# A change to a kernel

A Trainium2 kernel in raw Bass. Each change is traced through the code before it is run; then its result is given, and at the end why.

## The inputs

From the reference program:

~~~python
D_MODEL = 1024
BATCH = 1
SEQ = 256
DEPTH = 1
D_MIX = D_MODEL
SC_WIDTH = D_MIX // 4
SC_GROUPS = 4
SC_KERNEL = 3
GDN_WIDTH = D_MIX // 2
GDN_HEADS = 4
GDN_HEAD_DIM = GDN_WIDTH // GDN_HEADS
GDN_CONV = 4
GDN_CHUNK = 64
SB_WIDTH = D_MIX - SC_WIDTH - GDN_WIDTH
SB_HEADS = 4
SB_HEAD_DIM = SB_WIDTH // SB_HEADS
SB_BLOCK = 128
D_FF = 256 * ((8 * D_MODEL // 3 + 255) // 256)
FFN_CONV = 3
NORM_EPS = 1e-6
SPLIT_SIZES = (SC_WIDTH, SC_WIDTH, SC_WIDTH,
               GDN_WIDTH, GDN_WIDTH, GDN_WIDTH, GDN_WIDTH, GDN_HEADS, GDN_HEADS,
               SB_WIDTH, SB_WIDTH, SB_WIDTH)
D_IN_PROJ = 3 * SC_WIDTH + 4 * GDN_WIDTH + 2 * GDN_HEADS + 3 * SB_WIDTH
HEAD_DIM = 64
N_DIFF_HEADS = D_MODEL // 256
DIFF_WIDTH = N_DIFF_HEADS * 2 * HEAD_DIM
N_NAT_HEADS = D_MODEL // 128
NAT_WIDTH = N_NAT_HEADS * HEAD_DIM
MIX_WIDTH = DIFF_WIDTH + NAT_WIDTH
GRID_W = 64
NAT_KH_MAX = 8
NAT_KW = 16
Q_BLOCK = 128
N_EXPERTS = 32
TOP_K = 4
D_FF_EXPERT = D_MODEL
MOE_BLOCK = 128
def setup_inputs(seed=0):
    out = dict(first_inputs(seed))
    for name, value in second_inputs(seed + 1).items():
        if name != "x":
            out[name + "_2"] = value
    return out
def setup_inputs(seed=0):
    import zlib
    import numpy as np
    out = dict(_drawn_inputs(seed))
    spreads = {}
    factors = {'g_post_mix_2': 2.681,
     'lam_k2_2': 8.0,
     'g_subln_2': 2.942,
     'nat_rpb_2': 5.052,
     'g_post_ffn_2': 8.0,
     'b1_2': 8.0,
     'b2_2': 8.0}
    for name, (base, spread) in spreads.items():
        noise = np.random.default_rng([zlib.crc32(name.encode()), seed]).standard_normal(out[name].shape)
        drawn = base * np.exp(spread * noise) if base else spread * noise
        out[name] = __import__('jax').numpy.asarray(drawn.astype(out[name].dtype))
    for name, factor in factors.items():
        out[name] = (out[name] * factor).astype(out[name].dtype)
    return out
~~~

## The kernel

This version passes the check below. Parts that the changes do not touch are left out, as marked.

~~~python
from contextlib import ExitStack
import numpy as np
import concourse.bass as bass
from concourse import mybir
F32 = mybir.dt.float32
I32 = mybir.dt.int32
BF16 = mybir.dt.bfloat16
F32R = mybir.dt.float32r
ALU = mybir.AluOpType
ACT = mybir.ActivationFunctionType
AX_X = mybir.AxisListType.X
P = 128
D = 1024
L = 256
KC = D // P
T = L // P
DFF = 2816
NH = 4
M8 = T * NH
GCH = 64
NCH = L // GCH
NE = 32
TOPK = 4
CAP = 32
EPS = 1e-6
BIG = 1.0e30
NPIECE = 4096
PIN, PADA, PMO, PUP, PDN, PIN2, POUT = 7, 12, 2, 11, 6, 6, 2
FIRST = dict(inp=0)
# ... lines 30 to 35 left out
NSTREAM = FIRST["out"] + POUT
NSLOT1, NLOW, NSLOT = 4, 8, 9
NPMAX = 64
CO, _at = {}, 0
for _n, _w in (("ident", P), ("ones", P), ("before", P), ("slot", P), ("row", 64), ("count", NPMAX),
               ("upto", P), ("same", P), ("after", P), ("level", 6 * P), ("dist", 2 * L),
               ("window", 64)):
    CO[_n] = (_at, _w)
    _at += _w
NCONST = _at
VO, _at = {}, 0
for _n, _w in (("norm_mix", 8), ("norm_ffn", 8), ("pre_mix", 8), ("pre_ffn", 8), ("sconv", 6),
               ("gconv", 48), ("gnorm", 1), ("subln", 1), ("lam", 4), ("c", 8), ("ab", 64),
               ("alog", 4), ("dtb", 4), ("brt", NE), ("fconv", PUP * 12), ("router", KC * NE)):
    VO[_n] = (_at, _w)
    _at += _w
NVEC = _at
def first_block_and_moe(nc, consts, vecs, stream, bada, rows, natb, w1, w2, b1, b2, x, out):
    ctx = ExitStack()
    with ctx:
        TOTAL = 53100
        LOW = NLOW * NPIECE
        low = ctx.enter_context(nc.sbuf_tensor("low", [P, LOW], F32))
        high_part = ctx.enter_context(nc.sbuf_tensor("high_part", [P, TOTAL - LOW], F32))
        mem_at = nc.sbuf_base - 4 * TOTAL
        flat = ctx.enter_context(nc.psum_tensor("acc", [P, 8 * 512], F32))
        sems = {}
        def S(name):
            if name not in sems:
                sems[name] = ctx.enter_context(nc.semaphore(name))
            return sems[name]
        NORMS = [1, 2, "f", 3, "m", 4, "e"]
        SQUARES = dict(zip(NORMS, np.cumsum([T, T, T, T, 2 * T, T, 2 * T]).tolist()))
        STEPS = dict(
            pe_step=("ab_done gcol_done gb_done bb_done kk_done at_done krow vrow u w osum modc lams dsum lg pos cum pmt pp"),
            act_step=("eg dt wt_in osq orstd elam dsq do y_nat drstd ee"),
            dve_step=("sc_prod a8 screp egl_d gdt atm y_sc orinv y_gdn lamp nlam drinv y_diff mask lgs cnr cum_in"))
        STEPS = {engine: names.split() for engine, names in STEPS.items()}
        signalled = {engine: [] for engine in STEPS}
        def engine_of(name):
            return [engine for engine, names in STEPS.items() if name in names][0]
        def step(name):
            engine = engine_of(name)
            return S(engine), STEPS[engine].index(name) + 1
        def signal(name):
            engine = engine_of(name)
            signalled[engine].append(name)
            assert signalled[engine] == STEPS[engine][:len(signalled[engine])], name
            return S(engine), 1
        def at(off, n):
            assert off >= LOW or off + n <= LOW
            return low[:, off:off + n] if off < LOW else high_part[:, off - LOW:off - LOW + n]
        def bank(b, n=1):
            return flat[:, 512 * b:512 * (b + n)]
        def three(ap, a):
            return ap.rearrange("p (a b) -> p a b", a=a)
        ring = three(at(0, NLOW * NPIECE), NLOW)
        WORK = NSLOT1 * NPIECE
        base = NLOW * NPIECE
        X = three(at(base, 2048), T)
        XN = three(at(base + 2048, 2048), T)
        HT = three(at(base + 4096, 2048), KC)
        YT = three(at(base + 6144, 2048), KC)
        CST, VEC = base + 8192, base + 8192 + NCONST
        BC = VEC + NVEC
        EX = BC + 3072
        assert TOTAL - EX >= 5632 + 150
        WFIN, G1B, G2B = (at(BC + 1024 * i, 1024) for i in range(3))
        def const(name):
            o, w = CO[name]
            return at(CST + o, w)
        def vec(name):
            o, w = VO[name]
            return at(VEC + o, w)
        ident, ones, before, after = const("ident"), const("ones"), const("before"), const("after")
        upto, same = const("upto"), const("same")
        level = three(const("level"), 6)
        def W(i, n=1024):
            return at(WORK + 1024 * i, n)
        def E(i, n=1024, o=0):
            return at(EX + 1024 * i + o, n)
        SM = EX + 5632
        tiny = [SM]
        def small(n):
            r = at(tiny[0], n)
            tiny[0] += n
            assert tiny[0] <= TOTAL
            return r
        ssq, mean, rstd = small(4), small(2), small(2)
        A8, BET, GCOL, GLAST, EGC, EGL, BEG = (small(8) for _ in range(7))
        u8, v8, e8 = small(8), small(8), small(8)
        ea4 = small(4)
        MODC = small(32)
        GW1, GW2 = small(8), small(8)
        lam2, nlam = small(4), small(1)
        nmx, sme, rcs = small(4), small(4), small(4)
        silc = small(8)
        KT, QT, VT, GZ, ABC, BBC, EG, DT, MLT, ATM, XI, XIT, KB, KD, VB, WT = (W(i) for i in range(16))
        YL, CL, OT, U, VN = ABC, BBC, DT, XI, E(0)
        SBQ, SBK, SBV, SCP, SCB, SCY = (E(1 + i // 2, 512, 512 * (i % 2)) for i in range(6))
        SQR = E(4)
        OS = E(4)
        ST = E(5, 512)
        SB1 = at(base + 4096, 768)
        SB2 = at(base + 4096 + 768, 768)
        MODR = at(base + 2048, 1536)
        SCREP = at(base + 4096 + 1536, 256)
        UC = W(6)
        UC2 = W(7)
        DQ, DK, NQ, NK, DV, NV = (W(i) for i in range(6))
        NB = W(6, 4096)
        SC = [W(10, 512), at(WORK + 10240 + 512, 512)]
        PA = [W(11, 512), at(WORK + 11 * 1024 + 512, 512)]
        PT = [W(12, 512), at(WORK + 12 * 1024 + 512, 512)]
        DO = W(13)
        DSQ = W(14)
        DRS = W(15)
        def r32(name, off, n):
            return nc.alloc_sbuf_tensor_at(name, [P, n], F32R, offset=mem_at + 4 * off)[:, :]
        HI = [r32(f"w_hi{i}", WORK + 8192 + NPIECE * i, NPIECE) for i in range(2)]
        LO = [r32(f"w_lo{s}", NPIECE * s, NPIECE) for s in range(NSLOT1)]
        XHI, XLO = three(r32("x_hi", base + 6144, 2048), KC), three(r32("x_lo", base + 4096, 2048), KC)
        GTHI, GTLO = r32("gt_hi", WORK, 22 * L), r32("gt_lo", EX, 22 * L)
        WAB = [r32("ab_hi", EX, 64), r32("ab_lo", EX + 64, 64)]
        SPLIT = [n for part, count in (("inp", PIN), ("up", PUP), ("dn", PDN), ("in2", PIN2))
                 for n in range(FIRST[part], FIRST[part] + count)]
        def slot_of(n):
            s = n % NSLOT
            return ring[:, s, :] if s < NLOW else at(base + 4096, NPIECE)
        B1 = at(BC, 2048)
        tmp = [EX, EX + 5632]
        def temp(n):
            tmp[0] += n
            assert tmp[0] <= tmp[1]
            return at(tmp[0] - n, n)
        LG, MASK, EE, GATE, PM = (three(temp(64), T) for _ in range(5))
        LX, MR = three(temp(80), T), three(temp(80), T)
        V8, IR = three(temp(16), T), three(temp(16), T)
        GSUM, CNR, CCE, CCI, CT1 = temp(2), temp(1), temp(1), temp(1), temp(1)
        OH, RM = temp(NPMAX), temp(NPMAX)
        PP, GP = three(temp(T * NPMAX), T), three(temp(T * NPMAX), T)
        B2 = at(tmp[0], 1024)
        GLU, LIN, SIG, HID, AT = (temp(256) for _ in range(5))
        YS, GS, XG = temp(256), temp(256), three(temp(256), 2)
        SEL, SG, SGT = three(temp(T * CAP), T), three(temp(256), T), temp(256)
        OHB = temp(CAP // 2).bitcast(BF16)
        B1P = temp(1024).bitcast(BF16)
        PMT, GTT = temp(256), temp(256)
        passes = ctx.enter_context(nc.sbuf_tensor("passes", [1, 72], I32))
        H2R = XN
        slot_base = [len([n for n in range(NSTREAM) if n % NSLOT1 == s]) if s < NSLOT1 else 0 for s in range(NSLOT)]
        ESTEP = 3
        EPIECES = 6 * ESTEP
        NTURN = NE // ESTEP
        assert EPIECES % NSLOT == 0
        block = ctx.enter_context(nc.Block())
        def taken(n, slots=NSLOT1):
            return n // slots + 1
        UPEEL = 3
        assert (FIRST["up"] + UPEEL) % NSLOT1 == 0 and (PUP - UPEEL) % NSLOT1 == 0
        def piece(eng, n):
            eng.wait_ge(S(f"slot{n % NSLOT1}_loaded"), 16 * taken(n))
            return ring[:, n % NSLOT1, :]
        def used(n):
            for part, one, ends in (("out", "out_k", "out_done"), ("in2", "proj2", None), ("dn", "down_k", "down_done"),
                                    ("up", "up", None), ("mo", "mo_k", "mo_done"), ("ada", "ada", None), ("inp", "proj", None)):
                if n >= FIRST[part]:
                    j = n - FIRST[part]
                    if part in ("inp", "in2"):
                        return S(one), 2 * j + 2
                    if part == "ada":
                        return S(one), j // 4 + 1
                    if part == "up":
                        return S(one), j + 1
                    last = {"mo": PMO, "dn": PDN, "out": POUT}[part] - 1
                    return (S(ends), 4) if j == last else (S(one), j + 1)
        @block.sync
        def _(sp):
            sp.dma_start(at(base, 2048), x).then_inc(S("x_in"), 16)
            sp.dma_start(at(CST, NCONST), consts).then_inc(S("const_in"), 16)
            sp.dma_start(at(VEC, NVEC), vecs).then_inc(S("vec_in"), 16)
            def load(n):
                if n >= NSLOT1:
                    sp.wait_ge(*used(n - NSLOT1))
                sp.dma_start(ring[:, n % NSLOT1, :], stream[n]).then_inc(S(f"slot{n % NSLOT1}_loaded"), 16)
            for n in range(FIRST["ada"]):
                load(n)
            sp.dma_start(at(BC, 3072), rows).then_inc(S("rows_in"), 16)
            sp.wait_ge(S("xT"), 4)
            sp.dma_start(MODR, bada).then_inc(S("bada_in"), 16)
            for n in range(FIRST["ada"], FIRST["in2"] + 4):
                load(n)
            for n in range(FIRST["in2"] + 4, NSTREAM):
                load(n)
            sp.wait_ge(S("proj2"), 2 * PIN2)
            sp.dma_start(NB, natb).then_inc(S("natb_in"), 16)
            def expert_piece(i, n):
                e, r = divmod(n, 6)
                src = w1[bass.ds(4 * ESTEP * i + 4 * e + r, 1)] if r < 4 else w2[bass.ds(2 * ESTEP * i + 2 * e + r - 4, 1)]
                sp.dma_start(slot_of(n), src.rearrange("a p n -> (a p) n"))\
                  .then_inc(S(f"slot{n % NSLOT}_loaded"), 16)
            early = [s for s in range(NSLOT1) if (s - NSTREAM) % NSLOT1 < NSLOT1 - POUT]
            for n in early + list(range(NSLOT1, NLOW)) + [s for s in range(NSLOT1) if s not in early]:
                if n < NSLOT1:
                    sp.wait_ge(*used(NSTREAM - NSLOT1 + (n - NSTREAM) % NSLOT1))
                elif n == NSLOT1:
                    sp.wait_ge(*step("y_diff"))
                    sp.wait_ge(*step("y_nat"))
                expert_piece(0, n)
            sp.wait_ge(S("x4"), T)
            for part in range(3):
                sp.dma_start(B1[NE * part:NE * part + NE, :], b1).then_inc(S("b1_in"), 16)
            sp.dma_start(B2[0:NE, :], b2).then_inc(S("b_in"), 16)
            sp.wait_ge(S("h2r"), T)
            expert_piece(0, NLOW)
            with sp.Fori(0, NTURN) as i:
                for j in range(EPIECES):
                    sp.wait_ge(S("wused"), EPIECES * i + j + 1)
                    expert_piece(i, NSLOT + j)
            for n in range(NSLOT + NTURN * EPIECES, NE * 6):
                sp.wait_ge(S("wused"), n - NSLOT + 1)
                expert_piece(0, n)
            for t in range(T):
                sp.wait_ge(S("x5"), t + 1)
                sp.dma_start(out[:, 1024 * t:1024 * t + 1024], X[:, t, :]).then_inc(S("stored"), 16)
            sp.wait_ge(S("stored"), 32)
        def pe_norm(i):
            pe = nc.tensor
            pe.wait_ge(S("xn"), T * i)
            if i == 1:
                pe.wait_ge(S("const_in"), 16)
            for k in range(KC):
                for t in range(T):
                    o = 512 * (k // 2) + 256 * (k % 2) + 128 * t
                    last = nc.tensor.transpose(flat[:, o:o + 128], XN[:, t, 128 * k:128 * k + 128], ident)
                if k % 2:
                    last.then_inc(S("xT"), 1)
        def hT_ready(pe, i):
            pe.wait_ge(S("hT_dve"), 2 * i)
            pe.wait_ge(S("hT_act"), 2 * i)
        def pe_rows(n0, nk, lhs, done, first_bank=0):
            for k in range(nk):
                wp = piece(nc.tensor, n0 + k // 4)
                for t in range(T):
                    for h in range(2):
                        last = nc.tensor.matmul(bank(first_bank + 2 * t + h), lhs[:, k, 128 * t:128 * t + 128],
                                                wp[:, 1024 * (k % 4) + 512 * h:1024 * (k % 4) + 512 * h + 512],
                                                start=(k == 0), stop=(k == nk - 1))
                        if k == nk - 1:
                            last.then_inc(S(done), 1)
                if k % 4 == 3 and k < nk - 1:
                    last.then_inc(S(done.replace("done", "k")), 1)
        def split_columns(i, slot, hi, regions, norm=None):
            first = [len(regions) == 2 or j % 2 == 0 for j in range(len(regions))]
            wh, wl = three(hi, KC), three(slot, KC)
            xh, xl = XHI, XLO
            def one(o, cols, t, w, x, **flags):
                if t is None:
                    return nc.tensor.matmul(o, w[:, k, cols], x[:, k, :], **flags)
                return nc.tensor.matmul(o, x[:, k, 128 * t:128 * t + 128], w[:, k, cols], **flags)
            nc.tensor.wait_ge(S("hi_ready"), i + 1)
            for j, (o, cols, t) in enumerate(regions):
                for k in range(KC):
                    if norm is not None and j == 0 and k % 2 == 0:
                        nc.tensor.wait_ge(S("x_split"), 4 * (norm - 1) + k // 2 + 1)
                    one(o, cols, t, wh, xh, start=(k == 0 and first[j]), stop=False, skip_group_check=True)
                    last = one(o, cols, t, wh, xl, start=False, stop=False, skip_group_check=True)
            last.then_inc(S("hi_used"), 1)
            nc.tensor.wait_ge(S("lo_ready"), i + 1)
            lasts = []
            for o, cols, t in regions:
                for k in range(KC):
                    last = one(o, cols, t, wl, xh, start=False, stop=(k == KC - 1), skip_group_check=True)
                lasts.append(last)
            return lasts
        def conv_free(eng, g):
            if g < 6:
                eng.wait_ge(S("gconv_done"), g + 1)
            elif g < 9:
                eng.wait_ge(S("proj_act"), g - 5)
            elif g == 9:
                eng.wait_ge(*step("sc_prod"))
            else:
                eng.wait_ge(S("proj_act"), g - 6)
        @block.tensor
        def _(pe):
            mm = nc.tensor.matmul
            pe_norm(1)
            for j in range(PIN):
                regions = []
                for g in (2 * j, 2 * j + 1):
                    if g >= 4:
                        conv_free(pe, g - 4)
                    for c in range(2):
                        o = flat[:, 512 * (g % 4) + 256 * c:512 * (g % 4) + 256 * c + 256]
                        a0 = 256 * (g % 2)
                        if g < 13:
                            regions.append((o, slice(a0 + 128 * c, a0 + 128 * c + 128), None))
                        else:
                            regions.append((o, slice(a0, a0 + 256), c))
                lasts = split_columns(j, LO[j % NSLOT1], HI[j % 2], regions, norm=1 if j == 0 else None)
                lasts[1].then_inc(S("proj"), 1)
                lasts[3].then_inc(S("proj"), 1)
            pe.wait_ge(S("wab"), 2)
            wh, wl = (three(w, KC) for w in WAB)
            for t in range(T):
                o = flat[:, 2048 + 8 * t:2048 + 8 * t + 8]
                for k in range(KC):
                    xh, xl = (x[:, k, 128 * t:128 * t + 128] for x in (XHI, XLO))
                    mm(o, xh, wh[:, k, :], start=(k == 0), stop=False)
                    mm(o, xh, wl[:, k, :], start=False, stop=False)
                    last = mm(o, xl, wh[:, k, :], start=False, stop=(k == KC - 1))
            last.then_inc(*signal("ab_done"))
            scr = three(SCREP, KC)
            def ada(g, b, ks):
                wp = [three(piece(pe, FIRST["ada"] + 4 * g + j), KC) for j in range(4)]
                for k in ks:
                    for j in range(4):
                        last = mm(flat[32 * j:32 * j + 32, 512 * b:512 * b + 512], scr[:, k, :],
                                  wp[j][:, k, :], start=(k == 0), stop=(k == KC - 1))
                if k == KC - 1:
                    last.then_inc(S("ada"), 1)
            def pick(c):
                return ident[:, 32 * (c % 4):32 * (c % 4) + 1]
            def gate_rows(i):
                for h in range(2):
                    c = (4, 10)[i] + h
                    last = mm(bank(h), pick(c).broadcast_to([P, P]), three(MODR, 3)[:, c // 4, :], start=True, stop=True)
                last.then_inc(S("gtb"), 1)
            pe.wait_ge(*step("a8"))
            conv_free(pe, 11)
            mm(flat[:, 1536:1544], upto, A8, start=True, stop=True)
            mm(flat[:, 1544:1552], same, A8, start=True, stop=True).then_inc(*signal("gcol_done"))
            pe.wait_ge(S("abc"), 2)
            for m in range(M8):
                last = mm(flat[:, 2048 + 128 * m:2048 + 128 * m + 128], ABC[:, 128 * m:128 * m + 128], upto,
                          start=True, stop=True)
# ... lines 373 to 539 left out
            def up(j, i, slot, hi, norm=None):
                o = 512 * (4 + 2 * (j % 2))
                regions = [(flat[:, o + 256 * c:o + 256 * c + 256], slice(128 * c, 128 * c + 128), None) for c in range(4)]
                split_columns(i, slot, hi, regions, norm)[-1].then_inc(S("up"), 1)
# ... lines 544 to 600 left out
            def scores(u):
                q, k = (DQ, DK) if u < 8 else (NQ, NK)
                c, r = (u % 8) // 2, slice(64 * (u % 2), 64 * (u % 2) + 64)
                if u >= 2:
                    pe.wait_ge(S("sc_in"), u - 1)
                for t in range(T):
                    last = mm(flat[:, 512 * (u % 2) + 256 * t:512 * (u % 2) + 256 * t + 256],
                              q[r, L * c + P * t:L * c + P * t + P], k[r, L * c:L * c + L], start=True, stop=True)
                last.then_inc(S("scores"), 1)
            def turn(v):
                pe.wait_ge(S("pa"), v + 1)
                if v >= 2:
                    pe.wait_ge(S("pt"), v - 1)
                for kt in range(T):
                    for qt in range(T):
                        o = 1024 + 512 * (v % 2) + 256 * kt + 128 * qt
                        last = nc.tensor.transpose(flat[:, o:o + 128],
                                                   PA[v % 2][:, 256 * qt + 128 * kt:256 * qt + 128 * kt + 128], ident)
                last.then_inc(S("pat"), 1)
            def apply(v):
                pe.wait_ge(S("pt"), v + 1)
                if v < 4:
                    dst, vv = flat[:, 2048 + 256 * v:2048 + 256 * v + 256], [DV[:, 512 * kt + 128 * v:512 * kt + 128 * v + 128] for kt in range(T)]
                else:
                    n = v - 4
                    o = 3072 + 256 * (n // 2)
                    dst = flat[64 * (n % 2):64 * (n % 2) + 64, o:o + 256]
                    vv = [NV[:, 512 * kt + 64 * n:512 * kt + 64 * n + 64] for kt in range(T)]
                for kt in range(T):
                    last = mm(dst, vv[kt], PT[v % 2][:, 256 * kt:256 * kt + 256], start=(kt == 0), stop=(kt == T - 1))
                last.then_inc(S("ov"), 1)
# ... lines 632 to 693 left out
            pe.wait_ge(S("b_in"), 16)
            pe.wait_ge(S("b1_parts"), 7)
            for t in range(T):
                for h in range(2):
                    mm(bank(2 * t + h), GTT[0:32, 128 * t:128 * t + 128], B2[0:32, 512 * h:512 * h + 512],
                       start=True, stop=False, skip_group_check=True)
            def gather():
                for t in range(T):
                    for q in range(4):
                        last = mm(flat[32 * q:32 * q + 32, 3072:3328], SEL[:, t, :], H2R[:, t, 256 * q:256 * q + 256],
                                  start=(t == 0), stop=(t == T - 1))
                last.then_inc(S("g"), 1)
            def gather_transpose():
                for b in range(2):
                    last = nc.tensor.transpose(flat[:, 3584 + 128 * b:3584 + 128 * b + 128], GS[:, 128 * b:128 * b + 128], ident)
                last.then_inc(S("h"), 1)
            def scatter(quarters, signal, release=False):
                for t in range(T):
                    for q in quarters:
                        r = slice(32 * q, 32 * q + 32)
                        o = 1024 * t + 256 * q
                        last = mm(flat[:, o:o + 256], SGT[r, 128 * t:128 * t + 128], YS[r, :], start=False, stop=False,
                                  skip_group_check=True)
                        if release and t == 0 and q == quarters[0]:
                            last.then_inc(S("wused"), 1)
                last.then_inc(S(signal), 1)
            def up1(loaded, release):
                for kk in range(4):
                    wp = loaded(kk)
                    for b in range(2):
# ... lines 724 to 727 left out
                        if kk == 0 and b == 0:
                            for q in range(4):
                                mm(flat[32 * q:32 * q + 32, 2048:2560], OHB[0:3 * NE, :], B1P[0:3 * NE, 512 * q:512 * q + 512],
                                   start=False, stop=False)
                    if release and kk < 3:
# ... lines 733 to 748 left out
            def one_pass(p, loaded, release):
# ... lines 750 to 764 left out
                for b in range(2):
                    last = nc.tensor.transpose(flat[:, 2560 + 128 * b:2560 + 128 * b + 128], HID[:, 128 * b:128 * b + 128], ident)
                last.then_inc(S("at"), 1)
                pe.wait_ge(S("g_in"), p + 2)
                pe.wait_ge(S("sgt_in"), p + 2)
# ... lines 770 to 778 left out
            def expert(i, j):
                def loaded(r):
                    n = 6 * j + r
                    s = n % NSLOT
                    pe.wait_ge(S(f"slot{s}_loaded"), 16 * (EPIECES // NSLOT) * i + 16 * (slot_base[s] + n // NSLOT + 1))
                    return slot_of(n)
                first = pe.value_load(passes[0:1, bass.ds(ESTEP * i + j, 1)], min_val=0, max_val=NPMAX - 1)
                more = pe.value_load(passes[0:1, bass.ds(ESTEP * i + j + NE, 1)], min_val=0, max_val=L // CAP - 1)
                with pe.If(more > 0):
                    with pe.Fori(0, more) as r:
                        one_pass(first + r, loaded, False)
                one_pass(first + more, loaded, True)
            with pe.Fori(0, NTURN) as i:
                for j in range(ESTEP):
                    expert(i, j)
            for j in range(NE - NTURN * ESTEP):
                expert(NTURN, j)
            n_passes = pe.value_load(passes[0:1, 64:65], min_val=NE, max_val=NPMAX - 1)
            pe.wait_ge(S("y_in"), n_passes + 1)
            pe.wait_ge(S("sgt_in"), n_passes + 1)
# ... lines 799 to 802 left out
        def _(g):
# ... lines 804 to 810 left out
            g.tensor_tensor(nb, nb, const("window").unsqueeze(1).broadcast_to([P, 64, 64]), ALU.add).then_inc(S("window"), 1)
            g.wait_ge(S("b1_in"), 48)
            done = 0
            def part(out, a, b=None):
                nonlocal done
                if b is None:
                    g.tensor_copy(out, a).then_inc(S("b1_parts"), 1)
                else:
                    g.tensor_tensor(out, a, b, ALU.subtract).then_inc(S("b1_parts"), 1)
                done += 1
                g.wait_ge(S("b1_parts"), done)
            blocks = [slice(NE * i, NE * i + NE) for i in range(3)]
            part(B1P[0:3 * NE, :], B1[0:3 * NE, :])
            for i in (1, 2):
                for r in blocks[i:]:
                    part(B1[r, :], B1[r, :], B1P[r, :])
                    part(B1P[r, :], B1[r, :])
        def linked(eng, name):
            n = [0]
            def link(ins):
                n[0] += 1
                ins.then_inc(S(name), 1)
                eng.wait_ge(S(name), n[0])
            return link
        def act_square(i):
            a = nc.scalar
            if i == 1:
                a.wait_ge(S("x_in"), 16)
            else:
                a.wait_ge(S(f"x{i}"), T)
            for t in range(T):
                a.activation(XN[:, t, :], X[:, t, :], ACT.Square, accum_out=ssq[:, t:t + 1]).then_inc(S("ssq"), 1)
# ... lines 843 to 855 left out
        def high(out, x):
            return nc.vector.tensor_copy(out, x)
        def split_hi(i):
            v, n = nc.vector, SPLIT[i]
            slot = piece(v, n)
            if i >= 2:
                v.wait_ge(S("hi_used"), i - 1)
                v.wait_ge(S("lo_ready"), i - 1)
            high(HI[i % 2], slot).then_inc(S("hi_ready"), 1)
        def split_x(link, norm):
            v = nc.vector
            for b in range(4):
                if b % 2:
                    v.wait_ge(S("hT_act"), 2 * (norm - 1) + b // 2 + 1)
                else:
                    v.wait_ge(S("hT_dve"), 2 * (norm - 1) + b // 2 + 1)
                x, hi = HT[:, 2 * b:2 * b + 2, :], XHI[:, 2 * b:2 * b + 2, :]
                link(high(hi, x))
                v.tensor_tensor(XLO[:, 2 * b:2 * b + 2, :], x, hi.bitcast(F32), ALU.subtract).then_inc(S("x_split"), 1)
        def dve_norm(link, i, scale, shift=None, meanwhile=()):
            v = nc.vector
            v.wait_ge(S("ssq"), SQUARES[i])
            link(v.tensor_scalar(mean, ssq[:, 0:2], 1.0 / D, EPS, ALU.mult, ALU.add))
            v.reciprocal(mean, mean).then_inc(S("rinv"), 1)
            v.wait_ge(S("rstd"), NORMS.index(i) + 1)
            for t in range(T):
                v.tensor_scalar(XN[:, t, :], X[:, t, :], rstd[:, t:t + 1], None, ALU.mult).then_inc(S("xn"), 1)
            for j in meanwhile:
                split_hi(j)
            v.wait_ge(S("vec_in"), 16)
            for b in (0, 2):
                v.wait_ge(S("xT"), 4 * (i - 1) + b + 1)
                for k in (2 * b, 2 * b + 1):
                    if shift is None:
                        last = v.tensor_scalar(HT[:, k, :], flat[:, 256 * k:256 * k + 256], scale[:, k:k + 1], None, ALU.mult)
                    else:
                        last = v.tensor_scalar(HT[:, k, :], flat[:, 256 * k:256 * k + 256], scale[:, k:k + 1],
                                               shift[:, k:k + 1], ALU.mult, ALU.add)
                last.then_inc(S("hT_dve"), 1)
        @block.scalar
        def _(a):
# ... lines 897 to 1008 left out
            def probs(u):
                s = three(SC[u % 2], T)
                a.wait_ge(S("nmax"), u + 1)
                for t in range(T):
                    last = f(s[:, t, :], s[:, t, :], ACT.Exp, bias=nmx[:, 2 * (u % 2) + t:2 * (u % 2) + t + 1],
                             accum_out=sme[:, 2 * (u % 2) + t:2 * (u % 2) + t + 1])
                    last.then_inc(S("probs"), 1)
            def evac(v):
                a.wait_ge(S("pat"), v + 1)
                if v >= 2:
                    a.wait_ge(S("ov"), v - 1)
                f(PT[v % 2], bank(2 + v % 2), ACT.Copy).then_inc(S("pt"), 1)
# ... lines 1021 to 1049 left out
            a.wait_ge(*step("cum_in"))
            n_passes = a.value_load(passes[0:1, 64:65], min_val=NE, max_val=NPMAX - 1)
            with a.Fori(0, n_passes) as p:
                a.wait_ge(S("glu"), p + 1)
# ... lines 1054 to 1056 left out
                f(SGT, flat[:, 3584:3840], ACT.Copy).then_inc(S("sgt_in"), 1)
                a.wait_ge(S("at"), p + 1)
                f(AT, flat[:, 2560:2816], ACT.Copy).then_inc(S("at_in"), 1)
                a.wait_ge(S("h"), p + 2)
# ... lines 1061 to 1071 left out
        def _(v):
# ... lines 1073 to 1121 left out
            def modulation(g, b):
                v.wait_ge(S("bada_in"), 16)
                v.wait_ge(S("ada"), g + 1)
                tt(modr[:, g, :], modr[:, g, :], bank(b), ALU.add).then_inc(S("modr"), 1)
# ... lines 1126 to 1174 left out
            def cross(l):
                tt(three(CL, M8), three(MLT, M8), level[:, l, :].unsqueeze(1).broadcast_to([P, M8, P]), ALU.mult).then_inc(S("cl"), 1)
# ... lines 1177 to 1256 left out
                tt(s2[:, :, 256:384], s2[:, :, 256:384], mask, ALU.mult).then_inc(S("sb_a"), 1)
                if hp == 0:
                    v.wait_ge(*step("modc"))
                    link(v.tensor_copy(MODC, flat[:, 3584:3616]))
                    link(stt(GW1, MODC[:, 8:16], 1.0, vec("pre_mix"), ALU.add, ALU.mult))
                    link(stt(GW2, MODC[:, 24:32], 1.0, vec("pre_ffn"), ALU.add, ALU.mult))
                    v.wait_ge(S("rows_in"), 16)
                v.wait_ge(S("gtb"), hp + 1)
                g = (G1B, G2B)[hp]
                tt(g, g, bank(0, 2), ALU.mult).then_inc(S("gtb_in"), 1)
            def residual(done, signal, n):
                for t in range(T):
                    for h in range(2):
                        v.wait_ge(S(done), 2 * t + h + 1)
                        last = tt(X[:, t, 512 * h:512 * h + 512], X[:, t, 512 * h:512 * h + 512], bank(2 * t + h), ALU.add)
                    last.then_inc(S(signal), 1)
            residual("mo_done", "x2", 1)
            i_up = SPLIT.index(FIRST["up"])
            dve_norm(link, 2, vec("norm_ffn"), meanwhile=(i_up,))
            split_x(link, 2)
            split_hi(i_up + 1)
            fc3 = three(vec("fconv"), PUP)
            for j in range(PUP):
                uc = (UC, UC2)[j % 2]
                split_hi(i_up + j + 2)
                v.wait_ge(S("fconv_first"), j + 1)
                o = 2048 + 1024 * (j % 2)
                for tap in (1, 0):
                    sh = 2 - tap
                    for c in range(4):
                        last = stt(uc[:, 256 * c + sh:256 * c + 256], flat[:, o + 256 * c:o + 256 * c + 256 - sh],
                                   fc3[:, j, 3 * c + tap:3 * c + tap + 1], uc[:, 256 * c + sh:256 * c + 256], ALU.mult, ALU.add)
                    last.then_inc(S("fconv_done"), 1)
                    v.wait_ge(S("fconv_done"), 2 * j + 2 - tap)
                v.wait_ge(S("usilu"), j + 1)
                link(tt(uc[:, 0:512], uc[:, 0:512], uc[:, 512:1024], ALU.mult))
                link(high(GTHI[:, 512 * j:512 * j + 512], uc[:, 0:512]))
                tt(GTLO[:, 512 * j:512 * j + 512], uc[:, 0:512], GTHI[:, 512 * j:512 * j + 512].bitcast(F32), ALU.subtract).then_inc(S("gt"), 1)
            for j in range(2, PDN + 1):
                split_hi(SPLIT.index(FIRST["dn"]) + j)
            residual("down_done", "xf", 2)
            v.wait_ge(S("ssq"), SQUARES["f"])
            link(ts(mean, ssq[:, 0:2], 1.0 / D, EPS, ALU.mult, ALU.add))
            v.reciprocal(mean, mean).then_inc(S("rinv"), 1)
            v.wait_ge(S("rstd"), NORMS.index("f") + 1)
            for t in range(T):
                stt(X[:, t, :], X[:, t, :], rstd[:, t:t + 1], WFIN, ALU.mult, ALU.mult).then_inc(S("x3"), 1)
            v.wait_ge(S("x3"), T)
            i_in2 = SPLIT.index(FIRST["in2"])
            dve_norm(link, 3, GW1, MODC[:, 0:8], meanwhile=(i_in2 + 1,))
            split_x(link, 3)
            for j in range(2, PIN2):
                split_hi(i_in2 + j)
            lam = vec("lam")
            tt(lam2[0:64, 0:2], lam[0:64, 0:2], lam[0:64, 2:4], ALU.mult).then_inc(*signal("lamp"))
            v.wait_ge(*step("elam"))
            link(tt(nlam, lam2[:, 3:4], lam2[:, 2:3], ALU.subtract))
            ts(nlam, nlam, -0.2, None, ALU.add).then_inc(*signal("nlam"))
            v.wait_ge(*step("nlam"))
            def softmax(u):
                s = SC[u % 2]
                s3 = three(s, T)
                z = bank(u % 2)
                v.wait_ge(S("scores"), u + 1)
                if u >= 10:
                    v.wait_ge(S("pa"), u - 5)
                elif u >= 3:
                    v.wait_ge(S("pa"), (u - 1) // 2)
                if u < 8:
                    slope = 2.0 ** (-8.0 * (u // 2 + 1) / NH)
                    stt(s, const("dist"), -slope, z, ALU.mult, ALU.add).then_inc(S("sc_in"), 1)
                else:
                    v.wait_ge(S("window"), 1)
                    tt(s, NB[:, 512 * (u - 8):512 * (u - 8) + 512], z, ALU.add).then_inc(S("sc_in"), 1)
                v.wait_ge(S("sc_in"), u + 1)
                v.tensor_reduce(nmx[:, 2 * (u % 2):2 * (u % 2) + 2], s3, AX_X, ALU.max, negate=True).then_inc(S("nmax"), 1)
            def weigh(u):
                v.wait_ge(S("probs"), 2 * u + 2)
                r = rcs[:, 2 * (u % 2):2 * (u % 2) + 2]
                link(v.reciprocal(r, sme[:, 2 * (u % 2):2 * (u % 2) + 2]))
                s3 = three(SC[u % 2], T)
                w = u // 2 if u < 8 else u - 4
                pa3 = three(PA[w % 2], T)
                if w >= 2:
                    v.wait_ge(S("pat"), w - 1)
                if u < 8 and u % 2:
                    link(ts(r, r, nlam, None, ALU.mult))
                    for t in range(T):
                        last = stt(pa3[:, t, :], s3[:, t, :], r[:, t:t + 1], pa3[:, t, :], ALU.mult, ALU.add)
                    last.then_inc(S("pa"), 1)
                    v.wait_ge(S("pa"), w + 1)
                elif u < 8:
                    for t in range(T):
                        link(ts(pa3[:, t, :], s3[:, t, :], r[:, t:t + 1], None, ALU.mult))
                else:
                    for t in range(T):
                        last = ts(pa3[:, t, :], s3[:, t, :], r[:, t:t + 1], None, ALU.mult)
                    last.then_inc(S("pa"), 1)
            softmax(0)
            for u in range(1, 16):
                softmax(u)
                weigh(u - 1)
            weigh(15)
            v.wait_ge(*step("dsum"))
            link(ts(DRS, bank(0, 2), 1.0 / P, EPS, ALU.mult, ALU.add))
            v.reciprocal(DRS, DRS).then_inc(*signal("drinv"))
            v.wait_ge(*step("do"))
            link(ts(DO, DO, vec("subln"), 1.0 - 0.2, ALU.mult, ALU.mult))
            v.wait_ge(*step("drstd"))
            tt(YT[:, 0:4, :], three(DO, NH), three(DRS, NH), ALU.mult).then_inc(*signal("y_diff"))
            def gated(which, ready, gate, signal):
                v.wait_ge(S("ssq"), SQUARES[which])
                s4 = ssq.rearrange("p (t h) -> p t h", t=T)
                link(tt(mean.unsqueeze(2), s4[:, :, 0:1], s4[:, :, 1:2], ALU.add))
                link(ts(mean, mean, 1.0 / D, EPS, ALU.mult, ALU.add))
                v.reciprocal(mean, mean).then_inc(S("rinv"), 1)
                v.wait_ge(S("rstd"), NORMS.index(which) + 1)
                for t in range(T):
                    for h in range(2):
                        hs = slice(512 * h, 512 * h + 512)
                        link(stt(XN[:, t, hs], bank(2 * t + h), rstd[:, t:t + 1], gate[:, hs], ALU.mult, ALU.mult))
                    tt(X[:, t, :], X[:, t, :], XN[:, t, :], ALU.add).then_inc(S(signal), 1)
            gated("m", None, G1B, "x4")
            v.wait_ge(S("x4"), T)
            dve_norm(link, 4, GW2, MODC[:, 16:24])
            v.memset(IR[:, :, 4:8], -3.0e38)
            link(v.memset(LX[:, :, 32:36], -3.0e38))
            v.wait_ge(*step("lg"))
            link(tt(LG, three(flat[:, 2048:2112], T), vec("brt").unsqueeze(1).broadcast_to([P, T, NE]), ALU.add))
            link(v.tensor_copy(LX[:, :, 0:32], LG))
            for t in range(T):
                link(v.max(V8[:, t, :], LG[:, t, :]))
            link(v.tensor_copy(IR[:, :, 0:4], V8[:, :, 0:4]))
            for t in range(T):
                link(v.match_replace(MR[:, t, 0:36], IR[:, t, :], LX[:, t, 0:36], 3.0e38))
            tt(MASK, MR[:, :, 0:32], LG, ALU.not_equal).then_inc(*signal("mask"))
            tt(EE, LG, V8[:, :, 0:1].broadcast_to([P, T, NE]), ALU.subtract).then_inc(*signal("lgs"))
            v.wait_ge(*step("mask"))
            v.wait_ge(*step("ee"))
            link(tt(EE, EE, MASK, ALU.mult))
            link(v.tensor_reduce(GSUM, EE, AX_X, ALU.add))
            link(v.reciprocal(GSUM, GSUM))
            tt(GATE, EE, GSUM.unsqueeze(2).broadcast_to([P, T, NE]), ALU.mult).then_inc(S("gate"), 1)
            v.wait_ge(*step("pos"))
            link(stt(PM, MASK, -1000.0, three(flat[:, 2560:2624], T), ALU.mult, ALU.add))
            ts(PM, PM, 1000.0, None, ALU.add).then_inc(S("gate"), 1)
            cnt = flat[0:32, 2624:2625]
            link(ts(CNR[0:32], cnt, float(CAP), 1.0, ALU.is_gt, ALU.add))
            for i in range(2, L // CAP):
                link(stt(CNR[0:32], cnt, float(CAP * i), CNR[0:32], ALU.is_gt, ALU.add))
            ts(CNR[0:32], CNR[0:32], 0.0, None, ALU.add).then_inc(*signal("cnr"))
            v.wait_ge(*step("cum"))
            v.wait_ge(*step("cnr"))
            link(v.tensor_copy(CCE[0:32], flat[0:32, 3072:3073]))
            v.tensor_copy(passes[0:1, 0:32], flat[0:1, 3073:3105])
            ts(passes[0:1, 32:64], flat[0:1, 3105:3137], -1.0, None, ALU.add)
            v.tensor_copy(passes[0:1, 64:65], flat[0:1, 3137:3138]).then_inc(*signal("cum_in"))
            link(tt(CCI[0:32], CCE[0:32], CNR[0:32], ALU.add))
            count = const("count")[0:32, :]
            link(ts(OH[0:32], count, CCI[0:32], None, ALU.is_lt))
            stt(OH[0:32], count, CCE[0:32], OH[0:32], ALU.is_ge, ALU.mult).then_inc(S("oh"), 1)
            link(ts(RM[0:32], count, CCE[0:32], -float(CAP), ALU.subtract, ALU.mult))
            v.wait_ge(S("oh"), 1)
            tt(RM[0:32], RM[0:32], OH[0:32], ALU.mult).then_inc(S("oh"), 1)
            for part in (1, 2):
                link(v.tensor_copy(OH[NE * part:NE * part + NE, :], OH[0:NE, :]))
            v.wait_ge(*step("pmt"))
            link(v.tensor_copy(PMT[0:32], flat[0:32, 3584:3840]))
            v.tensor_copy(GTT[0:32], flat[0:32, 3840:4096]).then_inc(S("pmt_in"), 1)
            v.wait_ge(S("h2r"), 1)
            v.tensor_copy(H2R[:, 0, :], bank(0, 2)).then_inc(S("h2r_in"), 1)
            v.wait_ge(*step("pp"))
            link(v.tensor_copy(PP, three(flat[:, 2048:2048 + T * NPMAX], T)))
            link(v.tensor_copy(GP, three(flat[:, 2176:2176 + T * NPMAX], T)))
            v.memset(SGT, 0.0).then_inc(S("sgt_in"), 1)
            v.memset(YS, 0.0).then_inc(S("y_in"), 1)
            slot = const("slot")
            def select(p):
                for t in range(T):
                    last = ts(SEL[:, t, :], slot[:, 0:CAP], PP[:, t, bass.ds(p, 1)], None, ALU.is_equal)
                last.then_inc(S("sel"), 1)
            def select_gated(p):
                v.tensor_copy(OHB[0:3 * NE, :], OH[0:3 * NE, bass.ds(p, 1)].broadcast_to([3 * NE, CAP])).then_inc(S("ohb"), 1)
                for t in range(T):
                    last = ts(SG[:, t, :], slot, PP[:, t, bass.ds(p, 1)], GP[:, t, bass.ds(p, 1)], ALU.is_equal, ALU.mult)
                last.then_inc(S("sg"), 1)
            def swiglu(p):
                v.wait_ge(S("w1"), p + 1)
                ts(GLU, flat[:, 2048:2304], 7.0, None, ALU.min).then_inc(S("glu"), 1)
                ts(LIN, flat[:, 2304:2560], 7.0, -7.0, ALU.min, ALU.max).then_inc(S("lin"), 1)
                v.wait_ge(S("lin"), p + 1)
                v.wait_ge(S("glu"), p + 1)
                stt(HID, LIN, 1.0, GLU, ALU.add, ALU.mult).then_inc(S("hid"), 1)
                v.wait_ge(S("hid"), p + 1)
                v.wait_ge(S("sig"), p + 1)
                tt(HID, HID, SIG, ALU.mult).then_inc(S("act"), 1)
            select(0)
            select_gated(0)
            v.wait_ge(S("g"), 1)
            v.tensor_copy(GS, flat[:, 3072:3328]).then_inc(S("g_in"), 1)
            v.wait_ge(*step("cum_in"))
            n_passes = v.value_load(passes[0:1, 64:65], min_val=NE, max_val=NPMAX - 1)
            with v.Fori(0, n_passes) as p:
                v.wait_ge(S("g"), p + 1)
                select(p + 1)
                swiglu(p)
                v.wait_ge(S("g"), p + 2)
                v.wait_ge(S("h"), p + 1)
                v.tensor_copy(GS, flat[:, 3072:3328]).then_inc(S("g_in"), 1)
                v.wait_ge(S("sgtp"), p + 1)
                select_gated(p + 1)
            gated("e", None, G2B, "x5")
def _constants():
    c = np.zeros((P, NCONST), np.float32)
    i, j = np.arange(P)[:, None], np.arange(P)[None, :]
    def put(name, a):
        o, w = CO[name]
        c[:, o:o + w] = a
    chunk = (i // GCH) == (j // GCH)
    put("ident", i == j)
    put("ones", 1.0)
    put("before", i < j)
    put("after", i > j)
    put("slot", j % CAP)
    put("row", np.broadcast_to(i, (P, 64)))
    put("count", np.broadcast_to(np.arange(NPMAX)[None], (P, NPMAX)))
    put("upto", (i <= j) & chunk)
    put("same", chunk)
    lv = []
    for l in range(6):
        s = 1 << l
        lv.append(-1.0 * (((i // (2 * s)) == (j // (2 * s))) & ((i // s) % 2 == 0) & ((j // s) % 2 == 1)))
    put("level", np.concatenate(lv, 1))
    put("dist", np.concatenate([np.abs(np.arange(L)[None] - (P * t + i)) for t in range(T)], 1))
    col = np.arange(P)[:, None] % 64
    start = np.clip(col - 8, 0, 48)
    cc = np.arange(64)[None]
    put("window", np.where((cc >= start) & (cc < start + 16), 0.0, -BIG))
    return c
def _layout(inputs):
    g = {k: np.asarray(v) for k, v in inputs.items()}
    def cols(v):
        return v.reshape(-1, P).T
    vec = np.zeros((P, NVEC), np.float32)
    def put(name, a):
        o, w = VO[name]
        vec[:a.shape[0], o:o + w] = a
    put("norm_mix", cols(g["w_norm_mix"][0]))
    put("norm_ffn", cols(g["w_norm_ffn"][0]))
    put("pre_mix", cols(g["g_pre_mix_2"][0]))
    put("pre_ffn", cols(g["g_pre_ffn_2"][0]))
# ... lines 1508 to 1517 left out
    put("dtb", np.broadcast_to(g["gdn_dt_bias"], (P, 4)))
    put("brt", np.broadcast_to(g["b_router_2"], (P, NE)))
    fc = g["w_ffn_conv"][0].reshape(3, 2, PUP, 2, P)
    put("fconv", fc.transpose(4, 2, 1, 3, 0).reshape(P, PUP * 12))
    put("router", g["w_router_2"][0].reshape(KC, P, NE).transpose(1, 0, 2).reshape(P, KC * NE))
    def by_columns(w):
        return w.reshape(KC, P, -1, 512).transpose(2, 1, 0, 3).reshape(-1, P, NPIECE)
    def by_rows(w):
        return w.reshape(-1, 4, P, 1024).transpose(0, 2, 1, 3).reshape(-1, P, NPIECE)
    def sl(a, n):
        return win[:, a:a + n]
# ... lines 1529 to 1542 left out
    nb = g["nat_rpb_2"][0][:, dr[:, None, :, None], dc[None, :, None, :]].reshape(8, T, P, L)
    w1 = g["w1_2"][0].reshape(NE, 4, 2, P, 4, 256, 2).transpose(0, 1, 3, 2, 4, 6, 5).reshape(NE * 4, P, NPIECE)
    w2 = g["w2_2"][0].reshape(NE, 2, 4, P, 1024).transpose(0, 1, 3, 2, 4).reshape(NE * 2, P, NPIECE)
    b1 = g["b1_2"][0].reshape(NE, 4, 256, 2).transpose(0, 1, 3, 2).reshape(NE, 2048)
    return {
        "consts": _constants(), "vecs": vec, "stream": stream, "bada": bada.reshape(P, 1536),
        "rows": np.broadcast_to(rows, (P, 3072)), "natb": nb.transpose(2, 0, 1, 3).reshape(P, 4096),
        "w1": w1, "w2": w2, "b1": b1, "b2": g["b2_2"][0],
        "x": g["x"][0].reshape(T, P, D).transpose(1, 0, 2).reshape(P, T * D),
    }
def kernel(**inputs):
    import concourse.bacc as bacc
    from concourse.bass_utils import run_bass_kernel_spmd
    nc = bacc.Bacc("TRN2", target_bir_lowering=False, num_devices=1)
    arrays, args = {}, {}
    for name, a in _layout(inputs).items():
        arrays["in_" + name] = np.ascontiguousarray(a)
        args[name] = nc.dram_tensor("in_" + name, a.shape, mybir.dt.from_np(a.dtype), kind="ExternalInput").ap()
    args["out"] = nc.dram_tensor("out_0", (P, T * D), F32, kind="ExternalOutput").ap()
    first_block_and_moe(nc, **args)
    got = run_bass_kernel_spmd(nc, [arrays], core_ids=[0]).results[0]["out_0"]
    return got.reshape(P, T, D).transpose(1, 0, 2).reshape(1, L, D)
~~~

## The check

Each version is built for the chip and then run in the instruction-level simulator with its race detector on. The run must end, and the outputs must be finite and agree with the reference within bounds. A version can fail by a data race, a semaphore race, a deadlock, NaN or inf, wrong values, a read of memory that it has not written, or a refusal by the build. The simulator fills memory that was never written with NaN and refuses most reads of bytes that still belong to an earlier tile.

## Change 1, to the kernel above

~~~diff
--- before.py
+++ after.py
@@ -162,8 +162,9 @@
         def slot_of(n):
             s = n % NSLOT
             return ring[:, s, :] if s < NLOW else at(base + 4096, NPIECE)
-        B1 = at(BC, 2048)
-        tmp = [EX, EX + 5632]
+        B1P = at(EX, 1024).bitcast(BF16)
+        B1 = at(EX + 2048, 2048)
+        tmp = [EX + 1024, EX + 5632]
         def temp(n):
             tmp[0] += n
             assert tmp[0] <= tmp[1]
@@ -179,7 +180,6 @@
         YS, GS, XG = temp(256), temp(256), three(temp(256), 2)
         SEL, SG, SGT = three(temp(T * CAP), T), three(temp(256), T), temp(256)
         OHB = temp(CAP // 2).bitcast(BF16)
-        B1P = temp(1024).bitcast(BF16)
         PMT, GTT = temp(256), temp(256)
         passes = ctx.enter_context(nc.sbuf_tensor("passes", [1, 72], I32))
         H2R = XN
@@ -229,6 +229,8 @@
                 load(n)
             sp.wait_ge(S("proj2"), 2 * PIN2)
             sp.dma_start(NB, natb).then_inc(S("natb_in"), 16)
+            for part in range(3):
+                sp.dma_start(B1[NE * part:NE * part + NE, :], b1).then_inc(S("b1_in"), 16)
             def expert_piece(i, n):
                 e, r = divmod(n, 6)
                 src = w1[bass.ds(4 * ESTEP * i + 4 * e + r, 1)] if r < 4 else w2[bass.ds(2 * ESTEP * i + 2 * e + r - 4, 1)]
@@ -243,8 +245,6 @@
                     sp.wait_ge(*step("y_nat"))
                 expert_piece(0, n)
             sp.wait_ge(S("x4"), T)
-            for part in range(3):
-                sp.dma_start(B1[NE * part:NE * part + NE, :], b1).then_inc(S("b1_in"), 16)
             sp.dma_start(B2[0:NE, :], b2).then_inc(S("b_in"), 16)
             sp.wait_ge(S("h2r"), T)
             expert_piece(0, NLOW)
~~~

### Trace

1. Hunks in order.
   - `B1P` leaves the temp chain for `at(EX, 1024).bitcast(BF16)`.
   - `B1` moves from `at(BC, 2048)` to `at(EX + 2048, 2048)`, and `tmp` now starts at EX+1024.
   - The `B1P = temp(1024)` line goes.
   - The three `b1` DMAs on sp (semaphore `b1_in`, 48 in total) are issued after `NB`'s DMA.
   - The same three DMAs go from their place after `sp.wait_ge(S("x4"), T)`, which now guards only the `B2` DMA there.

2. The new temp addresses, as offsets from EX:
   - five 64s end at 1344; LX and MR at 1504; V8 and IR at 1536; five small ones at 1542
   - OH and RM end at 1670; PP and GP at 1926
   - `B2 = at(tmp[0], 1024)` covers 1926..2950 without advancing
   - GLU, LIN, SIG, HID, AT cover 1926..3206; YS to 3462, GS to 3718, XG to 3974
   - SEL to 4038, SG to 4294, SGT to 4550, OHB to 4566, PMT and GTT to 5078

   The limit is 5632, so the assert holds. `B1P` has 0..1024 to itself among the temps. `B1` has 2048..4096, and that range overlaps B2, part of GLU, LIN through SEL, and part of SG.

3. Does the early load hit live EX bytes? `GTLO` covers EX..EX+5632 and is read by the down matmuls. sp waits for `proj2` at 2·PIN2 = 4, which comes from later matmuls on the same PE. The Trainium skill states that matmuls start and complete in program order, so those reads are finished. `VN`, `SBQ` and `OS` belong to the earlier mixer. This closes for the printed users.

4. Do the conversion on gpsimd and its count still work? `g.wait_ge(S("b1_in"), 48)` needs all three DMAs in full. The parts are 1 whole copy, then i=1 gives 2 blocks × 2, and i=2 gives 1 block × 2, for 7 in all. That matches `pe.wait_ge(S("b1_parts"), 7)`. Each part waits for the one before. Shapes: 1024 fp32 columns bitcast to 2048 bf16, matching `B1`'s 2048. Legal operands, SBUF only.

5. Does anything keep the `B2` load off `B1`? `sp.dma_start(B2[0:NE, :], b2)` writes partitions 0..31 at 1926..2950. The first gpsimd part, `part(B1P[0:3 * NE, :], B1[0:3 * NE, :])`, reads partitions 0..95 at 2048..4096. They share partitions 0..31, columns 2048..2950. Before the B2 DMA, sp waits for `x4` at 2, expert slots, `y_diff` and `y_nat`. None is `b1_parts` or `b1_in`.

6. Could `x4` imply that gpsimd has finished its copy? `x4` comes from vector's `gated("m", ...)`, after the out projection. Vector meets gpsimd at `v.wait_ge(S("window"), 1)` in softmax. That increment sits on the tensor_tensor printed just before `g.wait_ge(S("b1_in"), 48)`. So x4 proves the window add and nothing about a part. Time probably puts the copy well ahead, but that is not a wait.

7. Is the B1 DMA at least ordered before the B2 DMA? The first one, part 0, writes rows 0..31 including 2048..2950, and B2's DMA writes the same bytes. Both are issued from sp. The Trainium skill's DMA page says two DMAs through the same queue are not ordered without a wait on the completion semaphore. sp waits for `b1_in` nowhere, and `x4` proves only the window add, which stands before gpsimd's own wait for `b1_in`, so this pair also has no ordering edge.

8. What did the old placement have? B1 lay at BC..BC+2048, apart from EX, so B2 and B1 never shared bytes. The `x4` wait then protected the gate row `G1B` that B1 overwrote. The new address avoids that row, so moving the loads ahead of x4 is harmless in that respect.

9. Other temps over B1: `v.memset(YS, 0.0)` writes 3206..3462 on all partitions, and `select(0)` writes SEL at 3974..4038. On vector the last printed waits before them are for PE results such as `pp`. The printed `b1_parts` wait on PE stands later, just before the bias matmuls. Lines 632 to 693 are left out, so whether an earlier wait exists is not visible. GLU is safe: it waits for `w1`, issued after PE's `b1_parts` wait.

10. PE waits for `b_in` and then `b1_parts`, which protects its own reads of B2 and B1P. It does not hold back the DMA that fills B2.

11. Weighing: space, counts and shapes hold. The unordered pair in steps 5 and 7 exists on every schedule for a detector that needs a semaphore path, whereas corrupted values would need an unlikely delay. Forecast: a data race between B2's load and B1's use or load.

Verdict before the run: it fails with a data race (chance of passing: 9 in 100).

### Result

The version failed with a data race.

~~~text
RaceCondition: Single-core race (core 0)
WRITE(high_part) without proper synchronization with prior op READ(high_part) which is Pool instruction #37, but this WRITE is only synchronized with Pool instructions through #36. The current op is SDMA packets on HWDGE queue of SP (qSPDynamicHW) engines 0,1,2,3,4,5,6,7,8,9,10,11,12,13,14,15 (#63 on engine 0).
Prior Instruction I-4975 :  PL TensorCopy wait:S[b1_in]>=48 out=[dt.bfloat16@high_part_set+28448:[[40664, 96], [1, 2048]]] in=[dt.float32@high_part_set+16272:[[20332, 96], [1, 2048]]]  update:S[b1_parts]++1
Current Instruction I-178 :  SP DMACopy wait:S[x4]>=2 out=[dt.float32@high_part_set+16150:[[20332, 32], [1, 1024]]] in=[dt.float32@in_b2_set:[[1024, 32], [1, 1024]]] queue=qSPDynamicHW mode=Copy oob_is_err=True cce_op=AluOpType.bypass single_packet=False ant_dge_precooked=True  update:S[b_in]+=16
~~~

## Trying a fix

Steps 5 and 6 found it: I-178 loads `B2` at EX+1926 behind only `x4`, over the `B1` that Pool's I-4975 reads from EX+2048. Both this load and vector's `YS` and `SEL` writes (step 9) must wait for all seven `b1_parts`.

~~~diff
--- before.py
+++ after.py
@@ -246,4 +246,5 @@
                 expert_piece(0, n)
             sp.wait_ge(S("x4"), T)
+            sp.wait_ge(S("b1_parts"), 7)
             sp.dma_start(B2[0:NE, :], b2).then_inc(S("b_in"), 16)
             sp.wait_ge(S("h2r"), T)
@@ -1429,4 +1430,5 @@
             link(v.tensor_copy(PP, three(flat[:, 2048:2048 + T * NPMAX], T)))
             link(v.tensor_copy(GP, three(flat[:, 2176:2176 + T * NPMAX], T)))
+            v.wait_ge(S("b1_parts"), 7)
             v.memset(SGT, 0.0).then_inc(S("sgt_in"), 1)
             v.memset(YS, 0.0).then_inc(S("y_in"), 1)
~~~

Seven parts follow `b1_in` at 48, so the new waits order both the `B1` loads and Pool's accesses before `B2`, `YS` and `SEL`. Pool needs `natb_in`, the window add and `b1_in`, all issued earlier by sp, so a waiting cycle looks unlikely. No eighth increment exists to disturb the count. The remaining risk is a left-out user of EX+2048 to EX+4096 or of `B1P`, which looks small. Chance of passing: 88 in 100.

The patched version passed the check.

The run confirms the two added waits together. The sp wait cures the fault and gives up letting the `B2` load overlap Pool's conversion. That this load must wait for all seven parts is false: it writes partitions 0..31, and only the first part touches `B1` there, so a wait for one would order this pair. Whether vector's wait is a must rests on left-out lines; no run tested it alone. "behind only `x4`" is false: sp also waited for `proj2`, `y_diff` and `y_nat`. "all issued earlier by sp" is false of the window add, Pool's own. The patched version was not run on a chip.

## Why change 1 failed

The rule, from the message, is that the write needs a synchronisation path from the prior read. A wait on `x4` gives a path to the window add in front of that read, not to the read. Before the change `B1` lay at BC, apart from `B2`, so the pair needed no order.

On a chip nothing in the printed code orders the pair, and a Trainium skill page calls unsynchronised access to the same memory a real hazard. A late copy would take b2 values as b1 values; whether timing allows it is not run.

The trace in hindsight. The forecast was right. Steps 5 and 6 decided it: they named B2's DMA against the first Pool copy and showed that `x4` proves only the window add. Step 3 has a false figure: `PIN2` is 6, so sp waits for `proj2` at 12, not 4; its conclusion does not depend on that figure.

Step 7's DMA-against-DMA pair is not named by the message; the skill page supports it, and the patched version's sp wait orders it, since the parts follow `b1_in` at 48.

Step 9 left open, because of left-out lines, whether vector's `YS` and `SEL` writes wait for Pool. The failing run did not settle that question, and the patched version adds a vector wait on `b1_parts` ahead of those writes. Step 9 omits `SG`, which covers 4038..4294 and so shares 4038..4096 with `B1`; `select_gated(0)` writes it on vector after the added wait.

To carry over. When a buffer moves into a region shared with later temporaries, list every overlapping tile in partitions and elements and find, for each new writer, a path of waits or explicit drains, direct or through other engines, from the completion of each earlier read or write of the shared bytes. A wait on an increment made before that access does not order it.
